# A change to a kernel

A Trainium2 kernel in Tile. Each change is traced through the code before it is run; then its result is given, and at the end why.

## The inputs

From the reference program:

~~~python
D_MODEL = 1024
BATCH = 1
SEQ = 1024
DEPTH = 2
N_MIXERS = 2
N_A = (DEPTH + 1) // 2
N_B = DEPTH // 2
N_META = 16
EXPAND = 2
E_CONV = EXPAND * D_MODEL
CONV_WIDTH = 3
E_MLSTM = EXPAND * D_MODEL
N_HEADS = 4
DV = E_MLSTM // N_HEADS
DK = DV // 2
QK = N_HEADS * DK
CHUNK = 64
RMS_EPS = 1e-6
kernel_name = "hybrid_shortconv_mlstm_interleaved"
_drawn_inputs = setup_inputs
def setup_inputs(seed: int = 0) -> dict:
    key = jax.random.key(seed)
    ks = jax.random.split(key, 12)
    f32 = jnp.float32
    x = jax.random.normal(ks[0], (BATCH, SEQ, D_MODEL), f32)
    meta_tokens = jax.random.normal(ks[1], (N_META, D_MODEL), f32)
    norm_w = 1.0 + 0.05 * jax.random.normal(ks[2], (DEPTH, D_MODEL), f32)
    conv_in_w = jax.random.normal(ks[3], (N_A, D_MODEL, 4 * E_CONV), f32) * D_MODEL ** -0.5
    conv_w = jax.random.normal(ks[4], (N_A, CONV_WIDTH, E_CONV), f32) * CONV_WIDTH ** -0.5
    conv_out_w = jax.random.normal(ks[5], (N_A, E_CONV, D_MODEL), f32) * E_CONV ** -0.5
    n_in = 2 * QK + 3 * E_MLSTM + 2 * N_HEADS
    mlstm_in_w = jax.random.normal(ks[6], (N_B, D_MODEL, n_in), f32) * D_MODEL ** -0.5
    i_bias = 0.1 * jax.random.normal(ks[7], (N_B, N_HEADS), f32)
    f_bias = jnp.linspace(3.0, 6.0, N_HEADS, dtype=f32)[None, :] + 0.1 * jax.random.normal(ks[8], (N_B, N_HEADS), f32)
    mlstm_gate_b = jnp.concatenate([i_bias, f_bias], axis=-1)
    mlstm_head_norm_w = 1.0 + 0.05 * jax.random.normal(ks[9], (N_B, E_MLSTM), f32)
    mlstm_out_w = jax.random.normal(ks[10], (N_B, E_MLSTM, D_MODEL), f32) * E_MLSTM ** -0.5
    final_norm_w = 1.0 + 0.05 * jax.random.normal(ks[11], (D_MODEL,), f32)
    return {"x": x, "meta_tokens": meta_tokens, "norm_w": norm_w, "conv_in_w": conv_in_w,
            "conv_w": conv_w, "conv_out_w": conv_out_w, "mlstm_in_w": mlstm_in_w,
            "mlstm_gate_b": mlstm_gate_b, "mlstm_head_norm_w": mlstm_head_norm_w,
            "mlstm_out_w": mlstm_out_w, "final_norm_w": final_norm_w}
def setup_inputs(seed=0):
    import zlib
    import numpy as np
    out = dict(_drawn_inputs(seed))
    spreads = {}
    factors = {'mlstm_head_norm_w': 4.128}
    for name, (base, spread) in spreads.items():
        noise = np.random.default_rng([zlib.crc32(name.encode()), seed]).standard_normal(out[name].shape)
        drawn = base * np.exp(spread * noise) if base else spread * noise
        out[name] = __import__('jax').numpy.asarray(drawn.astype(out[name].dtype))
    for name, factor in factors.items():
        out[name] = (out[name] * factor).astype(out[name].dtype)
    return out
~~~

## The kernel

This version passes the check below. Parts that the changes do not touch are left out, as marked.

~~~python
from contextlib import ExitStack
from copy import copy
from functools import partial
import concourse.bass as bass
import concourse.tile as tile
from concourse import bass_isa, mybir
from concourse._compat import with_exitstack
F32 = mybir.dt.float32
F16 = mybir.dt.float16
I32 = mybir.dt.int32
AF = mybir.ActivationFunctionType
ALU = mybir.AluOpType
AX = mybir.AxisListType
PSUM = bass.MemoryType.PSUM
DRAM = bass.MemoryType.DRAM
P = 128
D = 1024
KT = D // P
NMETA = 16
SEQ = 1024
TOK = NMETA + SEQ
TH = TOK // 2
NJ = 16
NG = 4
NH = 4
DV = 512
NC = 4
CHUNK = SEQ // NC
EPS = 1e-6
HALF = 512
RISE = 18
SPLIT0 = ((slice(0, 264), slice(264, 528)), (slice(528, 784), slice(784, 1040)))
SPLIT1 = tuple(tuple(slice(NMETA + p * 512 + i * 256, NMETA + p * 512 + (i + 1) * 256) for i in range(2)) for p in range(2))
WT = 12
UT = 7
QKV_SCALE = 2.0 ** -16
TINY = 2.0 ** -100
OPS = ("P1", "P2", "P6", "P5", "P7", "P3", "P4")
PASSES = ((0, 0), (0, 1), (1, 0))
def pair(t, *idx):
    return tuple(x[idx] for x in t)
@with_exitstack
def trunk(ctx, tc, hx, wci, wco, wqk, wv, woz, wg, wmo, cw, nw, gb, hnw, fnw, out):
    nc = tc.nc
    const = ctx.enter_context(tc.tile_pool(name="const", bufs=1))
    small = ctx.enter_context(tc.tile_pool(name="small", bufs=4))
    wraw = ctx.enter_context(tc.tile_pool(name="wraw", bufs=3))
    wsum = ctx.enter_context(tc.tile_pool(name="wsum", bufs=2))
    whl = ctx.enter_context(tc.tile_pool(name="whl", bufs=5))
    big = ctx.enter_context(tc.tile_pool(name="big", bufs=1))
    bounce = ctx.enter_context(tc.tile_pool(name="bounce", bufs=4, space=DRAM))
    spreading = {}
    class Largest:
        def __init__(self, mx, name, k=1, by_dram=False):
            if mx.shape[1] > k:
                m1 = small.tile([P, 2], F32, tag="m1", name=f"m0_{name}")[:, :k]
                nc.vector.tensor_reduce(out=m1, in_=mx.rearrange("p (k n) -> p k n", k=k), axis=AX.X, op=ALU.max)
                mx = m1
            self.name, self.all = name, []
            for i in range(k):
                if "psum" in spreading and not by_dram:
                    t = spreading["psum"](f"all_{name}_{i}")[:, :P]
                    nc.tensor.matmul(t, mx[:, i : i + 1].broadcast_to([P, P]), ident, start=True, stop=True)
                else:
                    row = bounce.tile([1, P], F32, tag="row", name=f"row_{name}_{i}")
                    nc.sync.dma_start(row.rearrange("o (p n) -> (o p) n", n=1), mx[:, i : i + 1])
                    t = spreading["pool"].tile([P, P], F32, tag="all", name=f"all_{name}_{i}")
                    nc.sync.dma_start(t, row.partition_broadcast(P))
                self.all.append(t)
        def get(self):
            m1 = small.tile([P, 2], F32, tag="m1", name=f"m1_{self.name}")[:, : len(self.all)]
            for i, t in enumerate(self.all):
                nc.vector.tensor_reduce(out=m1[:, i : i + 1], in_=t, axis=AX.X, op=ALU.max)
            return m1
    def exponent(mx, name):
        m1 = (mx if isinstance(mx, Largest) else Largest(mx, name)).get()
        nc.vector.tensor_scalar(out=m1, in0=m1, scalar1=TINY, scalar2=None, op0=ALU.max)
        e = small.tile([P, 1], I32, tag="e", name=f"e_{name}")
        nc.vector.tensor_scalar(out=e, in0=m1.bitcast(I32), scalar1=0x7F800000, scalar2=None, op0=ALU.bitwise_and)
        return e
    def block_scale(mx, t, name):
        e = exponent(mx, name)
        s = small.tile([P, 1], F32, tag="s", name=f"s_{name}", bufs=8)
        inv = small.tile([P, 1], F32, tag="inv", name=f"inv_{name}", bufs=8)
        nc.vector.tensor_scalar(out=s.bitcast(I32), in0=e, scalar1=-1.0, scalar2=float((254 + t) << 23), op0=ALU.mult, op1=ALU.add)
        nc.vector.tensor_scalar(out=inv.bitcast(I32), in0=e, scalar1=float(t << 23), scalar2=None, op0=ALU.subtract)
        return s, inv
    def times(a, b, name, tag="ds"):
        t = small.tile([P, 1], F32, tag=tag, name=name, bufs=8)
        nc.vector.tensor_scalar(out=t, in0=a, scalar1=b, scalar2=None, op0=ALU.mult)
        return t
    def absmax(out_, in_, axis=AX.X):
        nc.vector.tensor_reduce(out=out_, in_=in_, axis=axis, op=ALU.max, apply_absolute_value=True)
    def split(dst, raw, s, eng=None, only=("hi", "lo")):
        hi, lo = dst
        if "hi" in only:
            if s is None:
                nc.scalar.copy(hi, raw)
            else:
                nc.scalar.activation(hi, raw, AF.Identity, scale=s)
        if "lo" in only:
            if s is None:
                (eng or nc.vector).tensor_tensor(out=lo, in0=raw, in1=hi, op=ALU.subtract)
            else:
                nc.vector.scalar_tensor_tensor(out=lo, in0=raw, scalar=s, in1=hi, op0=ALU.mult, op1=ALU.subtract)
    class Unit:
        def __init__(self, src, name, a21=False, layer=None, plain=False):
            self.src, self.name, self.a21, self.layer, self.plain, self.left = src, name, a21, layer, plain, 5
            self.ops, self.r, self.mx, self.rooms, self.sums, self.raws, self.seen, self.by_call = {}, None, None, {}, [], None, set(), False
        def put(self, raw, names, tag, only=("hi", "lo")):
            n = raw.shape[1]
            if tag not in self.rooms:
                self.rooms[tag] = tuple(whl.tile([P, 2, 512], F16, tag=x, name=f"{x}{tag}_{self.name}") for x in ("whi", "wlo"))
            t = self.rooms[tag]
            split(pair(t, slice(None), slice(0, n)), raw, self.s, only=only)
            for i, x in enumerate(names):
                self.ops[x] = pair(t, slice(None), i)
        def load(self, which=(0, 1)):
            self.r = self.r or [None, None]
            for i in which:
                r = self.raws[i] if self.raws else wraw.tile([P, 2, 512], F32, tag="raw", name=f"r{i}_{self.name}")
                nc.sync.dma_start(r, self.src[:, 2 * i : 2 * i + 2])
                self.r[i] = r
        def largest(self, which=(0, 1)):
            if self.mx is None:
                self.mx = small.tile([P, 2], F32, tag="mx", name=f"mx_{self.name}")
            for i in which:
                absmax(self.mx[:, i : i + 1], self.r[i].rearrange("p a b -> p (a b)"))
            self.found(which)
        def found(self, which):
            self.seen |= set(which)
            if len(self.seen) == self.mx.shape[1]:
                if self.by_call:
                    self.m0 = small.tile([P, 1], F32, tag="m0", name=f"m0_{self.name}", bufs=2)
                    nc.vector.tensor_reduce(out=self.m0, in_=self.mx, axis=AX.X, op=ALU.max)
                else:
                    self.top = Largest(self.mx, self.name, by_dram=self.raws is not None)
        def spread(self):
            self.top = Largest(self.m0, self.name)
        def largest_in(self, *quarters):
            if self.mx is None:
                self.mx = small.tile([P, 4], F32, tag="mx4", name=f"mx_{self.name}", bufs=1)
            for i in quarters:
                absmax(self.mx[:, i : i + 1], self.r[i // 2][:, i % 2, :])
            self.found(quarters)
        def scales(self):
            self.s, self.inv = block_scale(self.top, WT, self.name)
            if self.layer is not None:
                self.ds = times(self.inv, inv_u[self.layer], f"ds_{self.name}")
        def sum(self, i):
            (a11, a12), (a21, a22) = ([r[:, x, :] for x in range(2)] for r in self.r)
            if i % 2 == 0:
                self.sums.append(wsum.tile([P, 2, 512], F32, tag="sum", name=f"s{i}_{self.name}"))
            t = self.sums[i // 2]
            s1, s2 = self.sums[0][:, 1, :], self.sums[0][:, 0, :]
            o, a, b, op = ((s1, a21, a22, ALU.add), (s2, s1, a11, ALU.subtract), (t[:, 0, :], a11, a21, ALU.subtract), (t[:, 1, :], a12, s2, ALU.subtract))[i]
            nc.gpsimd.tensor_tensor(out=o, in0=a, in1=b, op=op)
        def operands(self, step, *only):
            only = only or ("hi", "lo")
            if step == "a":
                self.put(self.r[0], ("P1", "P2"), step, only)
            elif step == "b":
                self.put(self.sums[0], ("P6", "P5"), step, only)
            elif step == "c":
                self.put(self.sums[1], ("P7", "P3"), step, only)
            elif self.a21:
                self.put(self.r[1], ("A21", "P4"), step, only)
            else:
                self.put(self.r[1][:, 1:2, :], ("P4",), step, only)
        def stages(self):
            if self.plain:
                if self.r is None:
                    self.load()
                yield
                if self.mx is None:
                    self.largest()
                yield
                self.scales()
                yield
                for step in "ad":
                    if step not in self.rooms:
                        self.operands(step)
                    yield
                return
            if self.r is None:
                self.load()
            if self.mx is None:
                self.largest()
            self.scales()
            if not self.sums:
                for i in range(4):
                    self.sum(i)
            yield
            for step in "abcd":
                self.operands(step)
                yield
    class GateUnit:
        def __init__(self, src, name):
            self.src, self.name, self.left = src, name, 2
        def stages(self):
            raw = wraw.tile([P, 2, 512], F32, tag="raw", name=f"raw_{self.name}")[:, 0, :]
            nc.sync.dma_start(raw, self.src)
            mx = small.tile([P, 2], F32, tag="mx", name=f"mx_{self.name}")[:, 0:1]
            absmax(mx, raw)
            top = Largest(mx, self.name)
            yield
            self.s, self.inv = block_scale(top, WT, self.name)
            self.w = whl.tile([P, 2, 512], F16, tag="whi", name=f"whl_{self.name}").rearrange("p a (k c) -> p (a k) c", c=128)
            split((self.w[:, :, 0:64], self.w[:, :, 64:128]), raw.rearrange("p (k c) -> p k c", c=64), self.s)
            yield
    units = {}
    order = []
    def announce(key, unit, by_steps=True):
# ... lines 214 to 224 left out
    def step():
        next(prep, None)
# ... lines 227 to 234 left out
    class Operands:
# ... lines 236 to 242 left out
        def hi(self, x, i, gs=None):
            for g in gs or range(len(self.q)):
                o, q = self.dst[g][x][0], self.q[g][i]
                if self.s is None:
                    nc.scalar.copy(o, q)
                else:
                    nc.scalar.activation(o, q, AF.Identity, scale=self.s)
# ... lines 250 to 268 left out
        def t3(self, eng=None):
            self.sub(1, 3, 1, eng)
        def t4(self, eng=None):
            self.sub(2, 2, 4, eng)
    def moving_ops(groups, s, eng=None):
# ... lines 274 to 278 left out
        u.t3(eng)
# ... lines 280 to 282 left out
        u.put("P7", 1)
# ... lines 284 to 325 left out
    nw_sb = const.tile([P, 2, KT], F32, name="nw_sb")
# ... lines 327 to 329 left out
    ones = const.tile([P, P], F32, name="ones")
    nc.vector.memset(ones, 1.0)
    ident = const.tile([P, P], F32, name="ident")
    nc.vector.memset(ident, 1.0)
    nc.gpsimd.affine_select(out=ident, in_=ident, pattern=[[-1, P]], compare_op=ALU.is_equal, fill=0.0, base=0, channel_multiplier=1)
    ident16 = const.tile([P, P], F16, name="ident16")
    nc.gpsimd.tensor_copy(ident16, ident)
    eps = const.tile([P, 1], F32, name="eps")
    nc.vector.memset(eps, EPS)
    root = const.tile([P, 1], F32, name="root")
# ... lines 340 to 344 left out
    with tc.tile_pool(name="rise", bufs=1, space=PSUM) as p:
# ... lines 346 to 349 left out
        for i in range(2):
            mx = small.tile([P, 1], F32, tag="mx", name=f"mx_nw{i}")
            absmax(mx, nw_sb[:, i, :])
            s, inv = block_scale(mx, UT, f"nw{i}")
            sk = const.tile([P, 1], F32, name=f"s_u{i}")
            nc.vector.tensor_copy(sk, s)
            ik = const.tile([P, 1], F32, name=f"inv_u{i}")
            nc.vector.tensor_copy(ik, inv)
            w = const.tile([P, KT], F32, name=f"nws{i}")
# ... lines 359 to 365 left out
    class Rstd:
# ... lines 367 to 381 left out
        def spread(self, blocks=None):
            run = blocks or slice(0, self.blocks)
            n = self.n
            for b in range(run.start, run.stop):
                row = self.r[:n, b : b + 1].broadcast_to([n, P])
# ... lines 387 to 400 left out
    class Normed:
# ... lines 402 to 412 left out
        def gain(self, x, gs=(0, 1)):
            for q, hv, w in self.tiles(x, gs):
                nc.scalar.activation(q, hv, AF.Identity, scale=w)
        def scale(self, x, rs, gs=(0, 1), eng=None):
# ... lines 417 to 445 left out
    def pool(stack, name, **kw):
        return stack.enter_context(tc.tile_pool(name=name, reuse_waits="tile", **{"bufs": 1, **kw}))
    cw_sb = const.tile([P, NJ, 3], F32, name="cw_sb")
    gb_sb = const.tile([64, 1], F32, name="gb_sb")
    hnw_sb = const.tile([P, NJ], F32, name="hnw_sb")
    fnw_sb = const.tile([P, KT], F32, name="fnw_sb")
    ps0, ahead = ExitStack(), ExitStack()
    with l0:
# ... lines 454 to 458 left out
        def v2(t):
            return t.rearrange("p (c n) -> p c n", c=2)
# ... lines 461 to 466 left out
        def used(acc):
            return acc[:, :, :QW]
        uo0 = [[tuple(p.tile([P, 2, TH], F16, name=f"u0_{r}_{x}_{i}") for x in ("hi", "lo")) for i in range(len(OPS))] for r, p in enumerate((kept_pool, ub_b))]
        cols = [slice(0, TH), slice(TH, TOK)]
        row = pool(t0, "row0")
        cx = row.tile([P, 2 + TOK], F32, name="cx")
        nc.vector.memset(cx[:, 0:2], 0.0)
        cxr = cx[:, 2:].rearrange("p (a n) -> p a n", a=2)
        def row_tile(tag, name):
            return row.tile([P, 2, TH], F32, tag=tag, name=name)
        def copy_out(acc, ds, tag, name):
            t = cpp.tile([P, 528], F32, tag="cp", name=f"{tag}_{name}")[:, :TH]
            nc.scalar.activation(v2(t), used(acc), AF.Identity, scale=ds)
            return t
        with ExitStack() as n0:
            nt = pool(n0, "nt0")
            b12 = tuple(nt.tile([P, 4, TH], F16, name=f"b12_{x}") for x in ("hi", "lo"))
# ... lines 484 to 509 left out
            with by_hand(mybir.EngineType.PE):
# ... lines 511 to 520 left out
                for t, src in ((cw_sb, cw), (gb_sb, gb), (hnw_sb, hnw), (fnw_sb, fnw)):
                    nc.sync.dma_start(t, src)
                zb, following = units["zb0"], units["xc1"]
# ... lines 524 to 533 left out
                u32.scale(2, rs0, (1,), nc.gpsimd)
                step()
                u32.scale(0, at0, (1,))
                unit = units["xc0"]
                u.hi("P1", 0, (0,))
                unit.operands("a", "hi")
                u.hi("P1", 0, (1,))
                u.lo("P1", 0, (0,))
                unit.operands("a", "lo")
                u.lo("P1", 0, (1,))
                squares(1, (2, 3))
                u32.scale(2, at0, (0,))
                unit.operands("d", "hi")
                plus(0, 1, nc.gpsimd)
                squares(1, (4, 5))
                u.hi("P2", 2, (1,))
                plus(2, 3, nc.gpsimd)
                unit.operands("d", "lo")
                squares(1, (6, 7))
                u.hi("P2", 2, (0,))
                zb.load((1,))
                following.load((0,))
                u.lo("P2", 2, (1,))
                plus(4, 5)
                plus(6, 7)
                u.lo("P2", 2, (0,))
                c11, c21 = acc_tile("c11_xc0"), acc_tile("c21_xc0")
                product(c11, "P1", "P1", True)
                total(1, (1, 3))
                product(c21, "A21", "P1", True)
                total(1, (5, 7))
                rstds[1].root()
                at1 = rstds[1].spread()
                rs1 = nt.tile([P, TH], F32, name="rs_a1")
                nc.scalar.copy(rs1, at1)
                u32.gain(3)
                zb.largest((0,))
                product(c11, "P2", "P2", False)
                u32.scale(1, at1)
                u32.scale(3, rs1, eng=nc.gpsimd)
                u.hi("B12", 1)
                u.lo("B12", 1)
                product(c21, "P4", "P2", False)
                zb.largest((1,))
                c22, c12 = acc_tile("c22_xc0"), acc_tile("c12_xc0")
                u.hi("P3", 3)
                product(c22, "A21", "B12", True)
                ds0 = unit.ds
                xt = row_tile("xz", "x_0")
                nc.scalar.activation(v2(xt[:, 0]), used(c11), AF.Identity, scale=ds0)
                u.lo("P3", 3)
                product(c12, "P1", "B12", True)
                zb.spread()
                for _ in range(5):
                    step()
                product(c22, "P4", "P3", False)
                step()
                step()
                product(c12, "P2", "P3", False)
                take("xc0")
                following.load((1,))
                u.t1()
                u.t2()
                u.hi("P6", 4)
                nc.vector.scalar_tensor_tensor(out=v2(cxr[:, 0]), in0=used(c21), scalar=ds0, in1=v2(xt[:, 0]), op0=ALU.mult, op1=ALU.mult)
                c2 = copy_out(c22, ds0, "c2", "xc0")
                u.lo("P6", 4)
                nc.scalar.activation(v2(xt[:, 1]), used(c12), AF.Identity, scale=ds0)
                nc.gpsimd.tensor_tensor(out=cxr[:, 1], in0=c2, in1=xt[:, 1], op=ALU.mult)
                for i in range(4):
                    following.sum(i)
                unit = take("zb0")
                d11, d12 = acc_tile("d11_zb0"), acc_tile("d12_zb0")
                product(d11, "P1", "P1", True)
                product(d11, "P2", "P2", False)
                product(d12, "P1", "B12", True)
                product(d12, "P2", "P3", False)
                u.hi("P5", 0)
                u.lo("P5", 0)
                yh = row_tile("y", "y_0")
                y = yh.rearrange("p a n -> p (a n)")
                zt = row_tile("xz", "z_0")
                following.largest((0,))
                u.t3()
                u.hi("P7", 1)
                nc.scalar.activation(y, cx[:, 2:], AF.Identity, scale=cw_sb[:, 0, 2:3])
                nc.scalar.activation(v2(zt[:, 0]), used(d11), AF.Silu, scale=unit.ds)
                following.largest((1,))
                d21 = acc_tile("d21_zb0")
                product(d21, "A21", "P1", True)
                product(d21, "P4", "P2", False)
                spreading["psum"] = lambda name: acc_tile(name)[:, 0]
                following.spread()
                for k in (1, 2):
                    nc.vector.scalar_tensor_tensor(out=y, in0=cx[:, 2 - k : 2 - k + TOK], scalar=cw_sb[:, 0, 2 - k : 3 - k], in1=y, op0=ALU.mult, op1=ALU.add)
                nc.scalar.activation(v2(zt[:, 1]), used(d12), AF.Silu, scale=unit.ds)
                for i in range(2):
                    nc.gpsimd.tensor_tensor(out=yh[:, i], in0=yh[:, i], in1=zt[:, i], op=ALU.mult)
                u.lo("P7", 1)
                d22 = acc_tile("d22_zb0")
                product(d22, "A21", "B12", True)
                product(d22, "P4", "P3", False)
                step()
                u.t4()
                step()
                u.hi("P4", 2)
                step()
                u.lo("P4", 2)
        spreading["psum"] = lambda name: acc_tile(name)[:, 0]
        tmp = pool(t0, "tmp0")
        gt = tuple(tmp.tile([P, 7, 2, TH], F16, name=f"g_{x}") for x in ("hi", "lo"))
        def project(name, on11, on12, on21, on22):
            unit = take(name)
            ops = unit.ops
            ds = unit.ds
            step()
            step()
            def run(x, acc, fresh):
                i = OPS.index(x)
                feed(spans(acc), lambda kt: pair(ops[x], slice(None), slice(kt * P, (kt + 1) * P)), lambda kt, c: pair(uo0[kt // 2][i], slice(None), kt % 2, c), 4, fresh)
            x = acc_tile(f"x_{name}")
            w = acc_tile(f"w_{name}")
            run("P1", x, True)
            p1 = copy_out(x, ds, "p1", name)
            run("P2", w, True)
            on11(w, ds, p1)
            step()
            run("P6", x, False)
            u2 = copy_out(x, ds, "u2", name)
            run("P5", w, True)
            p5 = copy_out(w, ds, "p5", name)
            step()
            run("P7", x, False)
            u3 = copy_out(x, ds, "u3", name)
            nc.gpsimd.tensor_tensor(out=u3, in0=u3, in1=p5, op=ALU.add)
            on22(u3)
            run("P3", w, False)
            on12(w, ds, u2)
            step()
            run("P4", x, False)
            on21(x, ds)
        def axpy(dst, acc, ds, addend):
            nc.vector.scalar_tensor_tensor(out=v2(dst), in0=used(acc), scalar=ds, in1=v2(addend), op0=ALU.mult, op1=ALU.add)
        def conv_tile(j, g, between):
            xt = row_tile("xz", f"x_{j}")
            c2 = []
            project(
                f"xc{j}",
                lambda acc, ds, p: axpy(xt[:, 0], acc, ds, p),
                lambda acc, ds, p: (
                    axpy(xt[:, 1], acc, ds, p),
                    nc.gpsimd.tensor_tensor(out=cxr[:, 1], in0=c2[0], in1=xt[:, 1], op=ALU.mult),
                ),
                lambda acc, ds: nc.vector.scalar_tensor_tensor(out=v2(cxr[:, 0]), in0=used(acc), scalar=ds, in1=v2(xt[:, 0]), op0=ALU.mult, op1=ALU.mult),
                lambda t: c2.append(t),
            )
            between()
            if j == NJ - 1:
                for un in range(2):
                    units[f"co3_{un}"].largest()
            yh = row_tile("y", f"y_{j}")
            y = yh.rearrange("p a n -> p (a n)")
            nc.scalar.activation(y, cx[:, 2:], AF.Identity, scale=cw_sb[:, j, 2:3])
            for k in (1, 2):
                nc.vector.scalar_tensor_tensor(out=y, in0=cx[:, 2 - k : 2 - k + TOK], scalar=cw_sb[:, j, 2 - k : 3 - k], in1=y, op0=ALU.mult, op1=ALU.add)
            zt = row_tile("xz", f"z_{j}")
            b2 = []
            def gate(i, acc, ds, p):
                axpy(zt[:, i], acc, ds, p)
                nc.scalar.activation(zt[:, i], zt[:, i], AF.Silu)
                nc.gpsimd.tensor_tensor(out=yh[:, i], in0=yh[:, i], in1=zt[:, i], op=ALU.mult)
                if i == 1:
                    nc.gpsimd.tensor_tensor(out=g[:, 1], in0=b2[0], in1=yh[:, 1], op=ALU.mult)
            project(
                f"zb{j}",
                lambda acc, ds, p: gate(0, acc, ds, p),
                lambda acc, ds, p: gate(1, acc, ds, p),
                lambda acc, ds: nc.vector.scalar_tensor_tensor(out=v2(g[:, 0]), in0=used(acc), scalar=ds, in1=v2(yh[:, 0]), op0=ALU.mult, op1=ALU.mult),
                lambda t: b2.append(t),
            )
        class Lane:
            def __init__(self, ops, new, pieces, quarter):
                self.ops, self.new, self.pieces, self.quarter = ops, new, pieces, quarter
        def add_product(name, groups, inv_g, copies, hook=None, direct_in=None, order=None):
            by_products = isinstance(inv_g, dict)
            taken = {}
            for un, gi in order or [(un, gi) for un in range(2) for gi in range(len(groups))]:
                lanes = groups[gi]
                if un not in taken:
                    unit = units.pop(f"{name}_{un}") if by_products else take(f"{name}_{un}")
                    taken[un] = unit.ops, None if by_products else times(unit.inv, inv_g, f"ds_{name}_{un}")
                    if not by_products:
                        step()
                        step()
                ops, ds = taken[un]
                if by_products:
                    ds = inv_g[un, gi]
                def run(op, lanes, accs, fresh):
                    for lane, acc in zip(lanes, accs):
                        for pieces in lane.pieces(acc):
                            for n in range(6):
                                (q, kt), passes = ((n // 2, n % 2), ((0, 0), (1, 0), (0, 1))) if by_products else ((n % 3, n // 3), PASSES)
                                a, b = passes[q]
                                for o, m, cols, opens in pieces:
                                    mm(
                                        o, ops[op][a][:, kt * 256 + m * P : kt * 256 + (m + 1) * P], lane.ops[op][b][:, kt, cols],
                                        fresh and opens and n == 0, n == 5,
                                    )
                                    fill()
# ... lines 743 to 775 left out
                run("P7", lanes, x, False)
                via_copy(lanes, x, 1, 1, "u3")
                done("P7", (1, 1))
# ... lines 779 to 784 left out
        def whole_lane(ops, m):
            return Lane(
                ops, lambda name: used(acc_tile(name)),
                lambda acc: [[(acc[:, c], m, slice(c * QW, (c + 1) * QW), True) for c in range(2)]],
                lambda un, mh, nh: v2(h[:, mh * 4 + un * 2 + m, cols[nh]]),
# ... lines 790 to 797 left out
        def copy_two(acc, ds, name):
            n = acc.shape[2]
            t = cpp.tile([P, 528], F32, tag="cp", name=name)[:, : 2 * n].rearrange("p (a n) -> p a n", a=2)
            nc.scalar.activation(t, acc, AF.Identity, scale=ds)
# ... lines 802 to 821 left out
        for j in range(NJ):
# ... lines 823 to 834 left out
            else:
                with by_hand():
                    for i, d in enumerate((d21, d22)):
                        nc.vector.scalar_tensor_tensor(out=v2(g_new[:, 0, i]), in0=used(d), scalar=unit.ds, in1=v2(yh[:, i]), op0=ALU.mult, op1=ALU.mult)
            absmax(m_new[:, jj : jj + 1], g_new[:, jj].rearrange("p a n -> p (a n)"))
# ... lines 840 to 856 left out
        uo = tuple(ub.tile([P, 7, 4, HALF], F16, name=f"u1_{x}") for x in ("hi", "lo"))
        um = ub.tile([P, KT, 48], F16, name="um")
# ... lines 859 to 863 left out
        def kept_tile(dtype=F16, n=TOK):
# ... lines 865 to 874 left out
        qkv = const.tile([P, 1], F32, name="qkv")
# ... lines 876 to 893 left out
        def meta_keys(pm, name):
            pm = pm.rearrange("p (m n) -> p m n", m=2)
            k32 = small.tile([P, 2, NMETA], F32, tag="k32", name=name, bufs=2)
            nc.scalar.activation(k32, pm[:, :, 32:48], AF.Identity, scale=qkv)
# ... lines 898 to 916 left out
        units["co3_1"].rooms = {"a": room("P7"), "b": room("P4"), "c": room("P3"), "d": room("P6")}
# ... lines 918 to 943 left out
        for unit in (k_unit, q_unit, v_unit):
# ... lines 945 to 970 left out
        def scale(x, part, gs, eng=None):
            u32.scale(x, tokens(rs[part] if eng else at[part], part), gs, eng)
        def meta_columns():
            nc.gpsimd.tensor_tensor(out=m32, in0=h[:, :, meta], in1=rs[0][:, None, meta].broadcast_to([P, KT, NMETA]), op=ALU.mult)
            nc.gpsimd.tensor_tensor(out=m32, in0=m32, in1=nws[1][:, :, None].broadcast_to([P, KT, NMETA]), op=ALU.mult)
# ... lines 976 to 981 left out
        plan = {
# ... lines 983 to 985 left out
            (0, 0, "P7"): [(co3, "b", "hi")],
# ... lines 987 to 991 left out
            (1, 0, "P7"): [(add, 0, vector)],
# ... lines 993 to 998 left out
            (0, 1, "P7"): [(u.hi, "P1", 0, first), (scale, 0, 0, second), (scale, 2, 0, second, pool_), (q_unit.largest, (1,))],
# ... lines 1000 to 1005 left out
            (1, 1, "P7"): [(q_unit.operands, "a", "hi"), (u.lo, "P2", 2, second, pool_)],
# ... lines 1007 to 1013 left out
        with by_hand(mybir.EngineType.PE):
# ... lines 1015 to 1036 left out
            def copy_acc(which, i, t):
                nc.scalar.activation(t, acc[which][:, i], AF.Identity, scale=qkv)
# ... lines 1039 to 1048 left out
            rooms = [[cpp.tile([P, 528], F32, tag="cp", name=f"c_{x}{i}").bitcast(F16)[:, :1024].rearrange("p (a n) -> p a n", a=2) for i in range(2)] for x in "kq"]
# ... lines 1050 to 1075 left out
            u.t3()
# ... lines 1077 to 1095 left out
            u.hi("P7", 1)
            u.lo("P7", 1)
            u.t4()
            sq_rooms = [nt.tile([P, 2, 264], F32, tag="sq", name=f"d_{i}", bufs=3).rearrange("p a n -> p (a n)").bitcast(F16) for i in range(3)]
# ... lines 1100 to 1110 left out
            for cols, src in ((real, pg.rearrange("p c n -> p (c n)")), (meta, pgm)):
                nc.scalar.activation(gate[:, cols], src[: 32 + NH], AF.Identity, scale=dsg[: 32 + NH], bias=gb_sb[: 32 + NH])
# ... lines 1113 to 1116 left out
            nc.scalar.activation(ga, gf, AF.Abs)
# ... lines 1118 to 1141 left out
            run("k", "P7", 0)
# ... lines 1143 to 1158 left out
            run("q", "P7", 0)
# ... lines 1160 to 1183 left out
            for c in range(1, NC):
                nc.gpsimd.tensor_tensor(out=qd[c], in0=qd[c], in1=dec[:, c - 1 : c].broadcast_to([P, 2, CHUNK]), op=ALU.mult)
# ... lines 1186 to 1192 left out
    one = pool(l1, "one1")
# ... lines 1194 to 1201 left out
    def project(name, sc, on11, on12, on21, on22, fresh_tile=w_tile, tokens_out=False, extra=None, during=None):
        unit = take(name)
        ops, s = unit.ops, unit.s
        ds = sc(unit)
# ... lines 1206 to 1218 left out
        def copy_out(acc, tag):
            t = fresh_tile(f"{tag}_{name}")
            nc.scalar.activation(t, acc, AF.Identity, scale=ds)
# ... lines 1222 to 1239 left out
        run("P7", x, False)
# ... lines 1241 to 1253 left out
    v_m, kw_m, p_m = (spots[0].bitcast(F16)[:NR, i : i + n] for i, n in ((0, DV), (DV, 256), (DV + 256, CHUNK)))
    one_m = one.tile([NR, 1], F16, name="one_m")
# ... lines 1256 to 1259 left out
    ones16 = one.tile([P, 1], F16, name="ones16")
    nc.vector.memset(ones16, 1.0)
    def q_or_k(hd, which, ip=None):
# ... lines 1263 to 1290 left out
    def score_units(hd, s_q, s_k):
        mx = small.tile([P, 2, 2], F32, tag="mxqk", name=f"mxqk{hd}", bufs=1)
        for i, t in enumerate((qt, kt_)):
            for mh in range(2):
                absmax(mx[:, i, mh : mh + 1], t[0][mh])
        mq = Largest(mx.rearrange("p a b -> p (a b)"), f"qk{hd}", 2).get()
# ... lines 1297 to 1310 left out
    def rows3(t, src, cols, sc=None):
        hi, lo = t[0:NMETA, cols], t[64 : 64 + NMETA, cols]
# ... lines 1313 to 1315 left out
        else:
            nc.scalar.activation(hi, src, AF.Identity, scale=sc)
            nc.vector.scalar_tensor_tensor(out=lo, in0=src, scalar=sc, in1=hi, op0=ALU.mult, op1=ALU.subtract)
        nc.gpsimd.tensor_copy(t[32 : 32 + NMETA, cols], hi)
    def values(hd, at, during):
        v = tuple(at.tile([P, 8, DV], F16, name=f"v{x}_{hd}") for x in ("hi", "lo"))
        kv = small.tile([P, 2], F32, tag="kv", name=f"kv{hd}", bufs=2)
        for un in range(2):
# ... lines 1324 to 1327 left out
            def meta_v(ops):
# ... lines 1329 to 1332 left out
                nc.scalar.activation(v32, sums[:, :, 32:48], AF.Identity, scale=qkv)
# ... lines 1334 to 1359 left out
    class Attention:
# ... lines 1361 to 1367 left out
        def weighted_keys(self):
# ... lines 1369 to 1373 left out
            for c in range(NC - 1):
                ps = s_tile(f"kw{hd}_{c}")
                room = n32[0][:, 0] if c == 0 else n32[1][:, 1 + c]
                t = tuple(room.bitcast(F16).rearrange("p (x b n) -> p x b n", x=2, b=2)[:, x] for x in range(2))
                for b in range(2):
                    by_tokens(ps[:, b * 256 : (b + 1) * 256], NMETA + c * CHUNK + b * P, P)
                for b in range(2):
                    w, src = wcol[:, 2 * c + b, hd : hd + 1], ps[:, b * 256 : (b + 1) * 256]
                    nc.scalar.activation(t[0][:, b], src, AF.Identity, scale=w)
# ... lines 1383 to 1387 left out
        def decayed_queries(self, c):
            t = tuple(self.at.tile([P, 2, CHUNK], F16, tag=f"qd{x}", name=f"qd{x}{self.hd}_{c}", bufs=2) for x in ("hi", "lo"))
            split(t, qd[c], self.c_q)
            self.qdc[c] = t
        def weights(self, c):
# ... lines 1393 to 1412 left out
            p = tuple(at.tile([P, CHUNK + P], F16, tag=f"p{x}", name=f"p{x}{hd}_{c}", bufs=3) for x in ("hi", "lo"))
# ... lines 1414 to 1425 left out
        def state(self, v, c):
# ... lines 1427 to 1444 left out
            t = tuple(at.tile([P, 2, DV], F16, tag=f"st{x}", name=f"st{x}{hd}_{c}", bufs=2) for x in ("hi", "lo"))
# ... lines 1446 to 1507 left out
        def norms(self, half, km):
# ... lines 1509 to 1524 left out
            nc.scalar.activation(den, pd, AF.Abs)
# ... lines 1526 to 1533 left out
    class Gates:
        def __init__(self, hd, zt, mxh):
            self.hd, self.zt, self.mxh = hd, zt, mxh
        def apply(self, which, un, mh, nh, t, eng=None):
# ... lines 1538 to 1546 left out
        def magnitude(self, et, nh):
            absmax(self.mxh[:, 4 * nh + et : 4 * nh + et + 1], n32[nh][:, et, :])
        def run(self, which, un, during=None):
            name = f"{'oz'[which]}{self.hd}_{un}"
            fn = AF.Silu if which else AF.Sigmoid
# ... lines 1552 to 1556 left out
            def done_acc(acc, ds):
                t = self.zt(f"f_{name}")
                nc.scalar.activation(t, acc, fn, scale=ds)
                self.apply(which, un, 1, 0, t)
            project(name, lambda unit: unit.ds, done(0, 0), done(0, 1), done_acc, done(1, 1), fresh_tile=self.zt, during=during)
    qk = score_units(0, q_unit.s, k_unit.s)
    def copies(acc, ds, name):
# ... lines 1564 to 1566 left out
        nc.scalar.activation(t, acc, AF.Identity, scale=ds)
# ... lines 1568 to 1579 left out
    def last_products(gates, zp, gp):
# ... lines 1581 to 1588 left out
        unit = take(f"z{hd}_1")
        ops, ds = unit.ops, unit.ds
# ... lines 1591 to 1594 left out
        def copy_out(acc, tag):
            t = gates.zt(f"{tag}_z_last")
            nc.scalar.activation(t, acc, AF.Identity, scale=ds)
            return t
        def axpy(acc, t):
            nc.vector.scalar_tensor_tensor(out=t, in0=acc, scalar=ds, in1=t, op0=ALU.mult, op1=ALU.add)
            nc.scalar.activation(t, t, AF.Silu)
            return t
        gt1 = gp.tile([P, 2, 7, 2, n], F16, name="mg_last")
# ... lines 1604 to 1609 left out
        places = [qd[c] for c in range(1, NC)] + rooms32("P7", 0)
# ... lines 1611 to 1640 left out
        def gain(part, kt, nh=None):
            for k in (kt, kt + 1):
                o = place(k, slice(part * HALF, (part + 1) * HALF) if nh is None else quarter(part, nh))[:, 0]
                nc.scalar.activation(o, o, AF.Identity, scale=fnw_sb[:, k : k + 1])
# ... lines 1645 to 1649 left out
        def normed_gained(kt, rs, cols, eng):
            o = place(kt, cols, 2)
            eng.tensor_tensor(out=o, in0=o, in1=rs[:, None, :].broadcast_to(list(o.shape)), op=ALU.mult)
        with by_hand(mybir.EngineType.PE):
# ... lines 1654 to 1670 left out
            run("P7", x, False)
# ... lines 1672 to 1683 left out
            gs[1].t3(nc.gpsimd)
# ... lines 1685 to 1692 left out
            def put(part, name):
                gs[part].put(name, {"P1": 0, "P2": 2, "P6": 4, "P5": 5, "P7": 1, "P3": 3, "P4": 2}[name])
            def gate():
                t = gates.zt("f_z_last")
                nc.scalar.activation(t, x, AF.Silu, scale=ds)
# ... lines 1698 to 1725 left out
            plan = {
                (0, 0, "P1"): [(put, 1, "P5"), (gate,), (gs[1].t4, pool_), (gates.magnitude, 2, 0)],
                (0, 0, "P2"): [(put, 1, "P7")],
                (0, 0, "P6"): [(put, 1, "P3")],
                (0, 0, "P5"): [(gates.magnitude, 3, 0), (put, 1, "P4"), (scale0,)],
                (0, 0, "P7"): [(put, 0, "P1"), (gs[0].t2, pool_), (put, 0, "P2"), (gs[0].t3, pool_)],
                (0, 0, "P3"): [(put, 0, "P6"), (gs[0].t4, pool_)],
                (0, 0, "P4"): [(put, 0, "P5")],
                (0, 1, "P1"): [(put, 0, "P7")],
# ... lines 1735 to 1737 left out
                (0, 1, "P7"): [(step,)],
# ... lines 1739 to 1744 left out
                (1, 0, "P7"): [(nc.scalar.activation, root, eps, AF.Sqrt), (squares_of, 1, 1), (add, 1, vector), (add, 1, vector)],
# ... lines 1746 to 1751 left out
                (1, 1, "P7"): [(half, 3), (gain, 0, 4), (add, 0, vector), (total, 0, 0)],
# ... lines 1753 to 1755 left out
            def hook(un, gi, name, quarters):
                if (un, gi) == (1, 1) and name != "P2":
                    for q in quarters:
                        square(0, q, name != "P7")
# ... lines 1760 to 1792 left out
    for hd in range(NH):
# ... lines 1794 to 1815 left out
        with ExitStack() as st:
            gp = pool(st, f"gp{hd}")
            gt = tuple(gp.tile([P, 7, 2, HALF], F16, name=f"mg{x}_{hd}") for x in ("hi", "lo"))
# ... lines 1819 to 1875 left out
~~~

## The check

Each version is built for the chip and then run in the instruction-level simulator with its race detector on. The run must end, and the outputs must be finite and agree with the reference within bounds. A version can fail by a data race, a semaphore race, a deadlock, NaN or inf, wrong values, a read of memory that it has not written, or a refusal by the build. The simulator fills memory that was never written with NaN and refuses most reads of bytes that still belong to an earlier tile. Tile gives a tile its slot at its first write; tiles of one tag take their slots in the order in which the code first writes them, while other ready work may be reordered; a deadlock over slots is found when the kernel is built.

## Change 1, to the kernel above

~~~diff
--- before.py
+++ after.py
@@ -48,6 +48,7 @@
     wsum = ctx.enter_context(tc.tile_pool(name="wsum", bufs=2))
     whl = ctx.enter_context(tc.tile_pool(name="whl", bufs=5))
     big = ctx.enter_context(tc.tile_pool(name="big", bufs=1))
+    junk = const.tile([P, 1], F16, name="junk")
     bounce = ctx.enter_context(tc.tile_pool(name="bounce", bufs=4, space=DRAM))
     spreading = {}
     class Largest:
@@ -125,7 +126,8 @@
             if self.mx is None:
                 self.mx = small.tile([P, 2], F32, tag="mx", name=f"mx_{self.name}")
             for i in which:
-                absmax(self.mx[:, i : i + 1], self.r[i].rearrange("p a b -> p (a b)"))
+                r = self.r[i].rearrange("p a b -> p (a b)")
+                nc.scalar.activation(junk.broadcast_to([P, 1024]), r, AF.Abs, accum_out=self.mx[:, i : i + 1])
             self.found(which)
         def found(self, which):
             self.seen |= set(which)
~~~

### Trace

1. Hunk 1 adds `junk`, a [128, 1] F16 tile in `const` (bufs=1), which costs a few bytes per partition. Hunk 2 affects only `Unit.largest`. Its VectorE absolute maximum over `self.r[i]` becomes a ScalarE `AF.Abs` with a step-0 F16 output and `accum_out=self.mx[:, i : i + 1]`. The tag `mx` keeps shape [P, 2] F32. `GateUnit`, `largest_in` and the activation-side `absmax` calls are unchanged.

2. What does `mx` hold now? The Trainium skill's page on ScalarE activation tables says the accumulator output adds the fp32 results along the free dim. So column i holds the sum of 1024 absolute values, not their maximum. The quantity is different, and its consumers decide whether that matters.

3. Can the new scale overflow F16? `exponent` takes the exponent bits of the largest entry, and `block_scale` gives s = 2^(12 - e). An fp32 sum of nonnegative terms never falls below its largest term, so e can only grow and s can only shrink. Before, the largest |raw * s| was below 2^13. Now it is the sum that stays below 2^13. The sums made by `sum(i)` combine up to four blocks, and they shrink equally.

4. How far does it shrink? For normal weights with deviation d, the sum is near 1024 * 0.8 * d, about 820d, and the maximum over partitions is perhaps 880d. The old maximum was near 4.5d to 5d. The ratio is about 2^7 to 2^8. The scaled deviation goes from roughly 2^10 to roughly 4.7 to 9.4.

5. Does the hi/lo pair lose accuracy at that size? For a value near 8, hi has spacing 2^-7 and lo is at most 2^-8. F16 represents lo near 2^-9 with spacing 2^-19, and its subnormal spacing is 2^-24. The error is near 2^-20 against 8, or 2^-23 relative. Even with subnormals below 2^-14 flushed, the loss is at most 2^-17 relative on the few elements with a tiny lo. `PASSES` already drops lo times lo, near 2^-22, so accuracy is essentially unchanged.

6. Is the smaller scale undone? `self.s, self.inv = block_scale(...)` computes both from the same e, and `self.ds = times(self.inv, inv_u[...])` carries the inverse. Both are exact powers of two, so a common factor cancels.

7. The fixed `qkv` scale of 2^-16 is the suspicious consumer. With activations near 2^7, weights near 2^3 and 1024 terms, an accumulator is near 2^15, which gives q and k near 0.5. In F16, hi has spacing near 2^-12 and lo is at most about 2^-12, with a subnormal step of 2^-24. That is still about 2^-23 relative. `score_units(0, q_unit.s, k_unit.s)` receives the actual scales and measures its own maxima. The rest of that rescaling is left out.

8. Is the output operand legal? `junk` has one column, and `broadcast_to([P, 1024])` gives 1024 elements at step 0, the count of the [P, 1024] input. It lies in SBUF, where F16 writes are ordinary. The input `r` is F32 in SBUF. The accumulator goes to an F32 SBUF column, and no PSUM is touched. The Trainium skill does not say that a repeated engine output is refused. `junk` is never read, so its final value does not matter, and F16 rounding there does not enter the fp32 accumulation.

9. Is anything unordered? Every `junk` writer is on ScalarE, which is a strict FIFO, and Tile tracks these writes. The `mx` columns are written by ScalarE and read in `Largest` or in the `m0` reduce on VectorE, and Tile inserts that cross-engine wait. The raw tile's release now also depends on the ScalarE reader.

10. Could slots deadlock? `mx` is first written at the same point in the code, and the DMA of `r` comes before it. For `zb`, `zb.load((1,))` comes before `zb.largest((0,))` and `zb.largest((1,))`, then `zb.spread()`. No operand is needed before it is produced. `junk` is the only tile of its name, in a one-slot pool, so it never waits for a release.

11. Activation table: the Trainium skill's ScalarE page places abs in every set as filler, so adding `Abs` brings no missing function. `AF.Abs` is already used in the kernel.

12. Weighing: the sum replaces the maximum, yet it remains a safe upper bound and its power of two cancels. The riskiest new access is the step-0 `junk` output with `accum_out`. Matching element counts and one in-order writer engine close it. Residual risk sits in omitted fixed-scale q, k and v code and in builder rules. The forecast is a pass.

Verdict before the run: it passes the check (chance of passing: 77 in 100).

### Result

The version was refused by the build.

~~~text
AssertionError: Activation output 0 (junk_73): the access pattern [[1, 128], [0, 1024]] ([step, count] pairs, steps in elements) names some elements more than once. No semaphore wait can go between two writes of one instruction, and bass does not define which of them stays (an accumulating DMA loses additions). Name each element once, or split the instruction into several, each waiting for the one before to complete.
  line 228, in step: next(prep, None)
  line 223, in all_stages: for _ in u.stages():
  line 178, in stages: self.largest()
  line 130, in largest: nc.scalar.activation(junk.broadcast_to([P, 1024]), r, AF.Abs, accum_out=self.mx[:, i : i + 1])
~~~

## Trying a fix

The message names output 0, `junk_73`, with pattern [[1, 128], [0, 1024]]: 128 partitions, then 1024 elements at step 0. `junk.broadcast_to([P, 1024])`, set in hunk 2 over the one-column tile of hunk 1, therefore names one F16 element 1024 times per partition. Step 8 matched the counts and let this pass, but the build refuses repeated elements within one output, whether or not they are read. The ScalarE sum needs a real scratch row. A full row costs 2048 bytes per partition; writing over `r` would lose the signs that `sum` and `put` need. Four pieces of 256 need 512 bytes and four accumulator columns per half, so `mx` needs eight columns and `found` must count them. No other printed output is broadcast.

~~~diff
--- before.py
+++ after.py
@@ -49,5 +49,5 @@
     whl = ctx.enter_context(tc.tile_pool(name="whl", bufs=5))
     big = ctx.enter_context(tc.tile_pool(name="big", bufs=1))
-    junk = const.tile([P, 1], F16, name="junk")
+    junk = const.tile([P, 256], F16, name="junk")
     bounce = ctx.enter_context(tc.tile_pool(name="bounce", bufs=4, space=DRAM))
     spreading = {}
@@ -125,9 +125,11 @@
         def largest(self, which=(0, 1)):
             if self.mx is None:
-                self.mx = small.tile([P, 2], F32, tag="mx", name=f"mx_{self.name}")
+                self.mx = small.tile([P, 8], F32, tag="mx", name=f"mx_{self.name}")
             for i in which:
                 r = self.r[i].rearrange("p a b -> p (a b)")
-                nc.scalar.activation(junk.broadcast_to([P, 1024]), r, AF.Abs, accum_out=self.mx[:, i : i + 1])
-            self.found(which)
+                for j in range(4):
+                    c = 4 * i + j
+                    nc.scalar.activation(junk, r[:, j * 256 : (j + 1) * 256], AF.Abs, accum_out=self.mx[:, c : c + 1])
+                self.found(range(4 * i, 4 * i + 4))
         def found(self, which):
             self.seen |= set(which)
~~~

Each output now names 256 distinct elements, and each accumulator has its own column. Both halves make eight entries in `seen`, matching `mx.shape[1]`, so the reduction starts once. A sum over 256 still bounds its largest magnitude, and the power-of-two scale is undone. Eight F32 columns take 32 bytes, within SBUF's padding. The main risk is the 512-byte `junk` in a full kernel; omitted uses of `mx` and fixed scales remain, but a pass is likelier. Chance of passing: 66 in 100.

The patched version was refused by the build.

~~~text
ValueError: Not enough space for pool "at0" with 32.59375 kb per partition, max_allocated=0 in MemoryType.SB. There was 32.21875 kb per partition left
  Pool allocated at kernel.py:451
  line 1876, in kernel: trunk(tc, *args, out)
~~~

### A second try, on top of the first

The first fault is gone: the output pattern no longer appears, and the patch fell short on space. Pool "at0" asks for 32.59375 kb per partition where 32.21875 are left, so 0.375 kb, or 384 bytes, are missing. The 512-byte `junk` took them; without it only 128 bytes would be spare there. `mx` with eight F32 columns still fits one 32-byte padded slot. A repair can bring the scratch down. A 64-column `junk` takes 128 bytes and a one-slot tile of sixteen F32 partial sums 64. To cover them, `s` and `inv`, padded to 32 bytes in eight slots each, can share one [P, 2] tile with nine slots: 512 bytes become 288. The net is 32 bytes below the original kernel, provided that omitted lines do not use those tags.

~~~diff
--- before.py
+++ after.py
@@ -49,5 +49,5 @@
     whl = ctx.enter_context(tc.tile_pool(name="whl", bufs=5))
     big = ctx.enter_context(tc.tile_pool(name="big", bufs=1))
-    junk = const.tile([P, 256], F16, name="junk")
+    junk = const.tile([P, 64], F16, name="junk")
     bounce = ctx.enter_context(tc.tile_pool(name="bounce", bufs=4, space=DRAM))
     spreading = {}
@@ -82,6 +82,6 @@
     def block_scale(mx, t, name):
         e = exponent(mx, name)
-        s = small.tile([P, 1], F32, tag="s", name=f"s_{name}", bufs=8)
-        inv = small.tile([P, 1], F32, tag="inv", name=f"inv_{name}", bufs=8)
+        both = small.tile([P, 2], F32, tag="s", name=f"s_{name}", bufs=9)
+        s, inv = both[:, 0:1], both[:, 1:2]
         nc.vector.tensor_scalar(out=s.bitcast(I32), in0=e, scalar1=-1.0, scalar2=float((254 + t) << 23), op0=ALU.mult, op1=ALU.add)
         nc.vector.tensor_scalar(out=inv.bitcast(I32), in0=e, scalar1=float(t << 23), scalar2=None, op0=ALU.subtract)
@@ -125,11 +125,12 @@
         def largest(self, which=(0, 1)):
             if self.mx is None:
-                self.mx = small.tile([P, 8], F32, tag="mx", name=f"mx_{self.name}")
+                self.mx = small.tile([P, 2], F32, tag="mx", name=f"mx_{self.name}")
             for i in which:
                 r = self.r[i].rearrange("p a b -> p (a b)")
-                for j in range(4):
-                    c = 4 * i + j
-                    nc.scalar.activation(junk, r[:, j * 256 : (j + 1) * 256], AF.Abs, accum_out=self.mx[:, c : c + 1])
-                self.found(range(4 * i, 4 * i + 4))
+                parts = small.tile([P, 16], F32, tag="parts", name=f"parts{i}_{self.name}", bufs=1)
+                for j in range(16):
+                    nc.scalar.activation(junk, r[:, j * 64 : (j + 1) * 64], AF.Abs, accum_out=parts[:, j : j + 1])
+                nc.vector.tensor_reduce(out=self.mx[:, i : i + 1], in_=parts, axis=AX.X, op=ALU.add)
+            self.found(which)
         def found(self, which):
             self.seen |= set(which)
~~~

The space total falls from 512 added bytes to 32 fewer than in the original kernel, so "at0" should fit. Sixteen sums of 64 added together give the changed statistic, with every output element named once, and `found` counts two columns again. New risks are the joint lifetime of `s` and `inv`, eased by a ninth slot, and the single `parts` slot, which its VectorE read frees. Fixed scales in omitted lines remain untested; a pass is more likely than not. Chance of passing: 68 in 100.

The patched version passed the check.

The run confirms that the patch cures the fault: the ScalarE sum stays, and the changed scale met the check's bounds; the patched version was not run on a chip. It gives up the single instruction per half for sixteen, plus a VectorE add over `parts`. The joint `s` and `inv` slots and the ninth slot were not tested alone, and the space total assumed that left-out lines do not use those tags.

## Why change 1 failed

The rule comes from the build: an output may name each element once, and the check looks at the output pattern, so that nothing reads `junk` is no exemption. Before the change `absmax` wrote one column of `mx` per partition and needed no scratch at all.

The second refusal has its own rule: a pool is placed only if its bytes per partition fit in what is left per partition. Distinct scratch elements cost space that a step-0 view did not, and the kernel had little to spare.

The trace in hindsight. Step 8 is where the forecast failed. It noted "1024 elements at step 0" and accepted the operand on matching counts and because `junk` is never read. The missing test was whether the destination names each element once. The printed broadcasts, such as `mx[:, i : i + 1].broadcast_to([P, P])` and `rs[:, None, :].broadcast_to(list(o.shape))`, are inputs, so they gave no precedent. The Trainium skill's DMA page draws the same line for DMAs: name each destination element once, while a source may repeat.

Step 9 considered order between instructions, which says nothing about repeated writes inside one. Step 12 named this access as the riskiest and closed it with the matching counts of step 8 and the in-order writer of step 9; neither bears on repeated elements within one output.

The conclusion of steps 3 to 7, that a sum in place of the maximum keeps the results within bounds, is borne out by the patched version, though its rough magnitudes were not measured. Step 1 counted the bytes of a one-column `junk`; a scratch with distinct elements needed its own count.

To carry over. When a change gives an instruction a new output pattern, such as a throwaway output for an `accum_out` reduction, write out the destination's [step, count] pairs and check that they name each element once: no step of 0 with a count above 1, and no rows that overlap. A broadcast is for inputs, even where the output is never read. Then count the bytes that a scratch with distinct elements takes from the later pools.
